# A change to a kernel

A Trainium2 kernel in raw Bass. Each change is traced through the code before it is run; then its result is given, and at the end why.

## The inputs

From the reference program:

~~~python
D_MODEL = 1024
BATCH = 1
SEQ = 1024
DEPTH = 2
EPS = 1e-6
D_ATT = D_MODEL // 2
D_HY = D_MODEL - D_ATT
ATT_HEADS = 4
ATT_V_DIM = D_ATT // ATT_HEADS
ATT_QK_DIM = ATT_V_DIM // 2
ROPE_DIM = ATT_QK_DIM // 4
ROPE_THETA = 500000.0
Q_BLOCK = 128
HY_SHORT_CONV = 3
HY_EMB_BANDS = 16
HY_EMB_DIM = 1 + 2 * HY_EMB_BANDS
HY_FILTER_FF = 64
HY_TARGET = 1e-2
HY_FAST_DECAY = 0.3
HY_SLOW_DECAY = 1.5
HY_MIN_DECAY = math.log(HY_TARGET) / HY_SLOW_DECAY
HY_MAX_DECAY = math.log(HY_TARGET) / HY_FAST_DECAY
IN_EVEN = 3 * D_ATT + 3 * D_HY
ML_HEADS = 4
ML_V_DIM = D_MODEL // ML_HEADS
ML_QK_DIM = ML_V_DIM // 2
ML_CHUNK = 128
SHORT_CONV = 3
ML_QK_W = 2 * ML_HEADS * ML_QK_DIM
IN_ODD = ML_QK_W + 2 * D_MODEL + 4 * ML_HEADS
N_GROUPS = 4
EXPERTS_PER_GROUP = 8
N_EXPERTS = N_GROUPS * EXPERTS_PER_GROUP
TOP_K = 2
D_EXPERT = D_MODEL // 2
MOE_BLOCK = 128
N_EVEN = (DEPTH + 1) // 2
N_ODD = DEPTH // 2
kernel_name = 'hybrid_diffattn_hyena_mlstm_hmoe_encoder'
~~~

The reference program's inputs, by name, type and shape:

~~~text
x: float32 [1, 1024, 1024]
mix_norm: float32 [2, 1024]
ffn_norm: float32 [2, 1024]
ev_w_in: float32 [1, 1024, 3072]
ev_q_norm: float32 [1, 64]
ev_k_norm: float32 [1, 64]
ev_lam_q1: float32 [1, 64]
ev_lam_k1: float32 [1, 64]
ev_lam_q2: float32 [1, 64]
ev_lam_k2: float32 [1, 64]
ev_subln: float32 [1, 128]
ev_hy_conv_w: float32 [1, 3, 1536]
ev_hy_conv_b: float32 [1, 1536]
ev_hy_f_w1: float32 [1, 33, 64]
ev_hy_f_b1: float32 [1, 64]
ev_hy_f_freq: float32 [1, 64]
ev_hy_f_w2: float32 [1, 64, 64]
ev_hy_f_b2: float32 [1, 64]
ev_hy_f_w3: float32 [1, 64, 1024]
ev_hy_skip: float32 [1, 512]
ev_w_out: float32 [1, 1024, 1024]
od_w_in: float32 [1, 1024, 3088]
od_conv_w: float32 [1, 3, 1024]
od_conv_b: float32 [1, 1024]
od_gate_b: float32 [1, 16]
od_out_norm: float32 [1, 1024]
od_w_out: float32 [1, 1024, 1024]
moe_wg: float32 [2, 1024, 4]
moe_bg: float32 [2, 4]
moe_we: float32 [2, 1024, 32]
moe_be: float32 [2, 32]
moe_w1: float32 [2, 32, 1024, 512]
moe_w3: float32 [2, 32, 1024, 512]
moe_w2: float32 [2, 32, 512, 1024]
~~~

## The kernel

This version passes the check below. Parts that the changes do not touch are left out, as marked.

~~~python
from contextlib import ExitStack
import numpy as np
import concourse.bass as bass
from concourse import mybir
F32 = mybir.dt.float32
I32 = mybir.dt.int32
ALU = mybir.AluOpType
ACT = mybir.ActivationFunctionType
AX = mybir.AxisListType.X
P = 128
D = 1024
T = 1024
NT = T // P
# ... lines 14 to 16 left out
AH = 4
DK = 64
DV = 128
ROPE = 16
NC = 2 * AH
HC = 512 // P
# ... lines 23 to 33 left out
NE = NG * EG
DE = 512
OVER = 15
NBLK = NE + OVER
# ... lines 38 to 50 left out
def build(nc, I, out):
    ctx = ExitStack()
    with ctx:
# ... lines 54 to 58 left out
        y_filled = nc.alloc_semaphore("y_filled")
# ... lines 60 to 75 left out
        def sb(stack, name, shape, dt=F32):
            return stack.enter_context(nc.sbuf_tensor(name, shape, dt))
        xs = nc.dram_tensor("x_scratch", (T, D), F32).ap()
        xn_d = nc.dram_tensor("xn_scratch", (T, D), F32).ap()
        so_d = nc.dram_tensor("sigmoid_o_scratch", (T, D), F32).ap()
        y_d = nc.dram_tensor("y_scratch", (NBLK * P, D), F32).ap()
        ring = sb(ctx, "ring", [P, RING, 4096])
        ident = sb(ctx, "ident", [P, P])
# ... lines 84 to 89 left out
        psum = ctx.enter_context(nc.psum_tensor("psum", [P, 8, 512], F32))
        def half_chunk(w, c0):
            return w[:, c0:c0 + HALF].rearrange("(k p) c -> p k c", p=P)
        def chunk_src(n):
            if n < S_HY:
                return half_chunk(I["ev_w_in"], 512 * (n - S_ATT))
            if n < S_OUT0:
                return half_chunk(I["ev_w_in"], 1536 + 512 * (2 - (n - S_HY)))
            if n < S_MOE0:
                return half_chunk(I["ev_w_out"], 512 * (n - S_OUT0))
            if S_ML <= n < S_OUT1:
                return half_chunk(I["od_w_in"], 512 * (n - S_ML))
            if S_OUT1 <= n < S_MOE1:
                return half_chunk(I["od_w_out"], 512 * (n - S_OUT1))
            layer, m = (0, n - S_MOE0) if n < S_ML else (1, n - S_MOE1)
            return expert_src(layer, m // 3, m % 3)
        def expert_src(layer, e, c):
            w = I[("moe_w1", "moe_w3", "moe_w2")[c]]
            rows = 1024 if c < 2 else 512
            r0 = (e + layer * NE) * rows
            return w[bass.ds(r0, rows), :].rearrange("(k p) c -> p k c", p=P)
# ... lines 111 to 127 left out
        def start_phase():
            (made,) = take(1)
            with nc.Block() as block:
                @block.sync
                def _(sp):
                    for t, name in ((ident, "c_ident"), (flip, "c_flip"), (ones, "c_ones"), (upper, "c_upper"),
                                    (cap_f, "c_cap_f"), (cap_b, "c_cap_b")):
                        sp.dma_start(t[:], I[name]).then_inc(consts_in, 16)
# ... lines 136 to 146 stand in the diff
            (gain_in, x_lo, x_hi, squared, mean_ok, root_ok, recip_ok, xn_ok, tr_lo, tr_hi, copied_lo,
             copied_hi, stored) = take(13)
            with ExitStack() as st:
                x_all = sb(st, f"x_all{name}", [P, NT, D])
                g_bc = sb(st, f"g_bc{name}", [P, D])
# ... lines 152 to 156 left out
                rows = src.rearrange("(j p) d -> p j d", p=P)
                with nc.Block() as block:
                    @block.sync
                    def _(sp):
                        sp.dma_start(x_all[:, 0:4, :], rows[:, 0:4, :]).then_inc(x_lo, 16)
                        sp.dma_start(x_all[:, 4:8, :], rows[:, 4:8, :]).then_inc(x_hi, 16)
                        sp.dma_start(g_bc[:], gain.partition_broadcast(P)).then_inc(gain_in, 16)
                        if store is not None:
                            for j in range(NT):
                                sp.wait_ge(xn_ok, j + 1)
                                sp.dma_start(store[j * P:(j + 1) * P, :], x_all[:, j, :]).then_inc(stored, 16)
                            sp.wait_ge(stored, 16 * NT)
                    @block.scalar
                    def _(act):
                        for j in range(NT):
# ... lines 172 to 174 left out
                            nc.scalar.activation(sq[:], x_all[:, j, :], ACT.Square,
                                                 accum_out=ss[:, j:j + 1]).then_inc(squared, 1)
                        act.wait_ge(mean_ok, 1)
                        nc.scalar.activation(sd[:], ms[:], ACT.Sqrt).then_inc(root_ok, 1)
                        for j in range(NT):
                            act.wait_ge(tr_lo, j + 1)
                            nc.scalar.copy(xnT[:, 0:4, j * P:(j + 1) * P],
# ... lines 182 to 184 left out
                    def _(dve):
                        def move(j):
                            dve.wait_ge(tr_hi, j + 1)
                            nc.vector.tensor_copy(xnT[:, 4:8, j * P:(j + 1) * P],
                                                  psum[:, 2 * (j % 4) + 1, :].rearrange("p (k t) -> p k t", k=4)
                                                  ).then_inc(copied_hi, 1)
# ... lines 191 to 196 left out
                        for j in range(NT):
# ... lines 198 to 200 left out
                            if j:
                                move(j - 1)
                        move(NT - 1)
                    @block.tensor
                    def _(pe):
                        for j in range(NT):
# ... lines 207 to 210 left out
                            for k in range(KD):
                                last = nc.tensor.transpose(
                                    psum[:, 2 * (j % 4) + k // 4, (k % 4) * P:(k % 4 + 1) * P],
                                    x_all[:, j, k * P:(k + 1) * P], ident[:])
# ... lines 215 to 217 left out
                end_phase()
        @phase
        def attention_project(qkT, v):
            (proj, qk_read, squared, summed, mean_ok, root_ok, normed, turned, qk_moved, v_copied, tab_in,
             chain) = take(12)
# ... lines 223 to 229 stand in the diff
                sin2 = sb(st, "sin2", [P, NT, ROPE])
                STEPS = 2 * NT
                with nc.Block() as block:
                    @block.sync
                    def _(sp):
                        sp.dma_start(gains[:, 0, :], I["ev_q_norm"].partition_broadcast(P)).then_inc(tab_in, 16)
                        sp.dma_start(gains[:, 1, :], I["ev_k_norm"].partition_broadcast(P)).then_inc(tab_in, 16)
                        sp.dma_start(cos2[:], I["c_cos2"]).then_inc(tab_in, 16)
                        sp.dma_start(sin2[:], I["c_sin2"]).then_inc(tab_in, 16)
                        refill(sp, S_ATT, S_HY, proj, NT)
                    @block.tensor
                    def _(pe):
                        def turn(i):
                            pe.wait_ge(normed, i + 1)
                            if i >= 2:
# ... lines 245 to 251 stand in the diff
                            if j == 0:
                                chunk_wait(pe, S_ATT + c)
                            if i >= 4:
                                if i - 4 < STEPS:
                                    pe.wait_ge(qk_read, i - 3)
                                else:
                                    pe.wait_ge(v_copied, i - 3 - STEPS)
                            for k in range(KD):
# ... lines 260 to 267 stand in the diff
                            act.wait_ge(turned, i + 1)
                            c, j = divmod(i, NT)
                            nc.scalar.copy(qkT[:, c, :, j * P:(j + 1) * P],
                                           psum[:, 4 + i % 2, :].rearrange("p (h t) -> p h t", h=AH)
                                           ).then_inc(qk_moved, 1)
                        for i in range(STEPS):
                            act.wait_ge(proj, i + 1)
                            if i >= 2:
                                act.wait_ge(summed, i - 1)
                            nc.scalar.activation(sq[:, i % 2, :], psum[:, i % 4, :], ACT.Square).then_inc(squared, 1)
# ... lines 278 to 302 stand in the diff
                            ).then_inc(qk_read, 1)
                            dve.wait_ge(qk_read, i + 1)
                            n = did(nc.vector.tensor_tensor(
                                q, q, gains[:, c, :].unsqueeze(1).broadcast_to([P, NC, DK]), ALU.mult))
                            dve.wait_ge(chain, n)
# ... lines 308 to 321 left out
                        for i in range(STEPS):
                            dve.wait_ge(squared, i + 1)
                            nc.vector.tensor_reduce(
                                stat[:, 2, i % 2, :], sq[:, i % 2, :].rearrange("p (n d) -> p n d", d=DK), AX, ALU.add
                            ).then_inc(summed, 1)
                            dve.wait_ge(summed, i + 1)
                            nc.vector.tensor_scalar(stat[:, 0, i % 2, :], stat[:, 2, i % 2, :], 1.0 / DK, EPS,
                                                    ALU.mult, ALU.add).then_inc(mean_ok, 1)
                            if i:
                                normalise(i - 1)
                        normalise(STEPS - 1)
# ... lines 333 to 345 stand in the diff
                lam = sb(st, "lam", [P, 4, DK])
# ... lines 347 to 392 stand in the diff
                        dve.wait_ge(lam_in, 64)
                        n = did(nc.vector.tensor_tensor(lp[:], lam[:, 0:2, :], lam[:, 2:4, :], ALU.mult))
                        dve.wait_ge(chain, n)
                        nc.vector.tensor_reduce(ls[:, 0:2], lp[:], AX, ALU.add).then_inc(lam_ok, 1)
                        dve.wait_ge(lam_ok, 2)
                        n = did(nc.vector.tensor_tensor(ls[:, 0:1], ls[:, 3:4], ls[:, 2:3], ALU.subtract))
                        dve.wait_ge(chain, n)
# ... lines 400 to 405 stand in the diff
                            n = did(nc.vector.reciprocal(r[:, b, :], l[:, b, :]))
                            dve.wait_ge(chain, n)
                            n = did(nc.vector.tensor_tensor(r[:, b, 1:2], r[:, b, 1:2], ls[:, 1:2], ALU.mult))
                            dve.wait_ge(chain, n)
# ... lines 410 to 471 stand in the diff
        def head_norm(name, o, heads, width, gain, post, gate, yT):
            (gain_in, gate_in0, gate_in1, squared, summed, mean_ok, root_ok, scaled, turned, copied,
             chain) = take(11)
            gate_in = (gate_in0, gate_in1)
            W = heads * width
            banks = W // 512
            with ExitStack() as st:
# ... lines 479 to 483 left out
                with nc.Block() as block:
                    @block.sync
                    def _(sp):
                        sp.dma_start(g_bc[:].rearrange("p (h w) -> p h w", w=gain.shape[-1]),
                                     gain.partition_broadcast(P)).then_inc(gain_in, 16)
                        if gate is not None:
                            for j in range(NT):
                                if j >= 2:
                                    sp.wait_ge(scaled, j - 1)
                                sp.dma_start(gt[:, j % 2, :], gate[j * P:(j + 1) * P, :]
                                             ).then_inc(gate_in[j % 2], 16)
                    @block.scalar
                    def _(act):
                        for j in range(NT):
                            if j >= 2:
                                act.wait_ge(summed, j - 1)
# ... lines 500 to 502 left out
                        for j in range(NT):
                            for b in range(banks):
                                act.wait_ge(turned, j * banks + b + 1)
                                nc.scalar.copy(yT[:, 4 * b:4 * b + 4, j * P:(j + 1) * P],
# ... lines 507 to 509 left out
                    def _(dve):
                        did = Tally(chain)
                        for j in range(NT):
                            dve.wait_ge(squared, j + 1)
                            nc.vector.tensor_reduce(ss[:, j, :], sq[:, j % 2, :].rearrange("p (h w) -> p h w", h=heads),
                                                    AX, ALU.add).then_inc(summed, 1)
                        dve.wait_ge(summed, NT)
# ... lines 517 to 523 left out
                        for j in range(NT):
                            for h in range(heads):
                                cols = slice(h * width, (h + 1) * width)
# ... lines 527 to 539 left out
                    def _(pe):
                        for j in range(NT):
                            pe.wait_ge(scaled, j + 1)
                            for b in range(banks):
# ... lines 544 to 546 left out
                                for k in range(4):
                                    last = nc.tensor.transpose(psum[:, n % 4, k * P:(k + 1) * P],
                                                               o[:, j, (4 * b + k) * P:(4 * b + k + 1) * P], ident[:])
                                last.then_inc(turned, 1)
                end_phase()
        @phase
        def out_phase(name, yT, s0, xsrc, xdst):
            (x_in, proj, added, stored) = take(4)
            with ExitStack() as st:
                x_all = sb(st, f"x_res{name}", [P, NT, D])
                rows = xsrc.rearrange("(j p) d -> p j d", p=P)
                dst = xdst.rearrange("(j p) d -> p j d", p=P)
                STEPS = 2 * NT
                with nc.Block() as block:
                    @block.sync
                    def _(sp):
                        sp.dma_start(x_all[:], rows).then_inc(x_in, 16)
                        refill(sp, s0, s0 + 2, proj, NT)
                    @block.scalar
                    def _(act):
                        for i in range(STEPS):
                            c, j = divmod(i, NT)
                            act.wait_ge(added, i + 1)
                            act.dma_start(dst[:, j, c * 512:(c + 1) * 512], x_all[:, j, c * 512:(c + 1) * 512]
                                             ).then_inc(stored, 16)
                        act.wait_ge(stored, 16 * STEPS)
                    @block.tensor
                    def _(pe):
                        for i in range(STEPS):
                            c, j = divmod(i, NT)
# ... lines 577 to 585 left out
                    def _(dve):
                        dve.wait_ge(x_in, 16)
                        for i in range(STEPS):
                            c, j = divmod(i, NT)
                            dve.wait_ge(proj, i + 1)
                            xp = x_all[:, j, c * 512:(c + 1) * 512]
                            nc.vector.tensor_tensor(xp, xp, psum[:, i % 8, :], ALU.add).then_inc(added, 1)
                end_phase()
        @phase
        def hyena_project(z, yT):
            (proj, padded, convolved, weights_in, edges, chain) = take(6)
            with ExitStack() as st:
# ... lines 598 to 601 left out
                STEPS = 3 * HC
                with nc.Block() as block:
                    @block.sync
                    def _(sp):
                        sp.dma_start(cw[:], I["hy_conv_w"]).then_inc(weights_in, 16)
                        sp.dma_start(cb[:], I["hy_conv_b"]).then_inc(weights_in, 16)
                        refill(sp, S_HY, S_OUT0, proj, HC)
                    @block.tensor
                    def _(pe):
                        for i in range(STEPS):
                            c, ct = divmod(i, HC)
# ... lines 613 to 616 left out
                            for half in range(2):
                                for k in range(KD):
                                    last = nc.tensor.matmul(psum[:, 2 * (i % 4) + half, :],
                                                            wide(S_HY + c)[:, k, ct * P:(ct + 1) * P],
                                                            xnT[:, k, half * 512:(half + 1) * 512],
# ... lines 622 to 624 left out
                    def _(act):
                        for i in range(STEPS):
                            act.wait_ge(proj, i + 1)
                            if i >= 2:
                                act.wait_ge(convolved, i - 1)
                            nc.scalar.copy(up[:, i % 2, 1:T + 1],
                                           psum[:, 2 * (i % 4):2 * (i % 4) + 2, :].rearrange("p a b -> p (a b)")
                                           ).then_inc(padded, 1)
                    @block.vector
                    def _(dve):
# ... lines 635 to 639 left out
                        for i in range(STEPS):
                            c, ct = divmod(i, HC)
# ... lines 642 to 659 left out
        def hyena_filter(z, zT, hs, hd, hinv):
            (tab_in, lin, argued, waved, filt, decayed, mixed, normed, turned, moved, skipped, chain,
             row_ok, summed, patched) = take(15)
            with ExitStack() as st:
# ... lines 664 to 683 left out
                with nc.Block() as block:
                    @block.sync
                    def _(sp):
                        for t, src in ((zp[:], I["c_positions"]), (w1[:], I["hy_w1"]), (w2[:], I["hy_w2"]),
                                       (w3[:], I["hy_w3"]), (fb[:], I["hy_fb"]), (tneg[:], I["c_tneg"]),
                                       (delta[:], I["c_delta"].partition_broadcast(P)), (skip[:], I["hy_skip"])):
                            sp.dma_start(t, src).then_inc(tab_in, 16)
                    @block.tensor
                    def _(pe):
                        def layer(w, x):
                            for half in range(2):
                                last = nc.tensor.matmul(psum[0:FF, half, :], w[:], x[:, half * 512:(half + 1) * 512],
                                                        start=True, stop=True)
                            last.then_inc(lin, 1)
                        def turn(n):
                            par, mt = divmod(n, NF)
                            if n >= 4:
                                pe.wait_ge(moved, n - 3)
                            for ct in range(HC):
                                t0 = par + 2 * mt * P
                                last = nc.tensor.transpose(psum[:, 4 + n % 4, ct * P:(ct + 1) * P],
                                                           z[:, ct, t0:t0 + 2 * P - 1:2], ident[:])
                            last.then_inc(turned, 1)
                        pe.wait_ge(tab_in, 16 * 8)
                        layer(w1, zp)
                        for n in range(4):
                            turn(n)
# ... lines 711 to 722 left out
                        for n in range(NT):
                            par, mt = divmod(n, NF)
                            t0 = par + 2 * mt * P
                            if n >= 2:
                                pe.wait_ge(summed, n - 1)
# ... lines 728 to 740 left out
                    def _(pool_e):
                        pool_e.wait_ge(patched, 2)
                        nc.gpsimd.memset(ab[0:1, 0, 1, :], 0.0).then_inc(mixed, 1)
                    @block.scalar
                    def _(act):
                        def size(n):
                            b = n % 2
                            act.wait_ge(summed, n + 1)
# ... lines 749 to 761 left out
                        for k in range(2):
                            act.wait_ge(argued, k + 1)
                            nc.scalar.activation(hdn[:], arg[:], ACT.Sin).then_inc(waved, 1)
                            for n in range(4 * k, 4 * k + 4):
                                act.wait_ge(turned, n + 1)
                                nc.scalar.copy(zT[:, n, :], psum[:, 4 + n % 4, :]).then_inc(moved, 1)
                        for ct in range(HC):
                            act.wait_ge(turned, NT)
                            nc.scalar.activation(z[:, ct, :], z[:, ct, :], ACT.Copy, scale=skip[:, ct:ct + 1]
                                                 ).then_inc(skipped, 1)
                        for n in range(NT):
                            if n >= 2:
                                act.wait_ge(summed, n - 1)
# ... lines 775 to 780 left out
                    def _(dve):
# ... lines 782 to 800 left out
                        for n in range(NT):
# ... lines 802 to 809 left out
                            nc.vector.tensor_tensor(hd[:, n, :], hf[:, b, :], hb[:, b, :], ALU.subtract).then_inc(summed, 1)
# ... lines 811 to 816 left out
        def hyena_forward(zT, hs, hd, Z):
# ... lines 818 to 820 left out
            with ExitStack() as st:
# ... lines 822 to 825 left out
                with nc.Block() as block:
                    @block.sync
                    def _(sp):
                        for n in range(PIECES):
                            if n >= BUFS:
                                sp.wait_ge(used, n - BUFS + 1)
                            sp.dma_start(tab[:, n % BUFS, :, :], I["c_dft"][n // 4, :, n % 4, :, :]
                                         ).then_inc(piece_ins[n % BUFS], 16)
# ... lines 834 to 862 left out
                    def _(act):
                        for n in range(PIECES):
                            act.wait_ge(zed, n + 1)
                            nc.scalar.copy(Z[:, n % 4, n // 4, :], psum[:, n % 4, :]).then_inc(copied, 1)
# ... lines 867 to 911 left out
        def hyena_inverse(z, Z, hinv, yT):
            (tab_a, tab_b, back, added, gated) = take(5)
            with ExitStack() as st:
                y = sb(st, "hy_y", [P, 2, 512])
                itab = xnT[:].rearrange("p k t -> p (k t)").rearrange("p (s k m) -> p s k m", s=4, k=NF)
                with nc.Block() as block:
                    @block.sync
                    def _(sp):
                        for par, got in ((0, tab_a), (1, tab_b)):
                            for s in (par, 2 + par):
                                sp.dma_start(itab[:, s, :, :], I["c_idft"][s]).then_inc(got, 16)
                    @block.tensor
                    def _(pe):
                        for i in range(2 * HC):
                            par, ct = divmod(i, HC)
                            pe.wait_ge(tab_b if par else tab_a, 32)
                            for n, (s, kt) in enumerate([(s, kt) for s in (par, 2 + par) for kt in range(NF)]):
                                last = nc.tensor.matmul(psum[:, i, :], Z[:, s, kt, ct * P:(ct + 1) * P],
                                                        itab[:, s, kt, :], start=(n == 0), stop=(n == 2 * NF - 1))
                            last.then_inc(back, 1)
# ... lines 932 to 944 left out
        def router(layer, row_of, gates, slots, ctrl):
            (tab_in, logit_ok, shifted, expd, picked, placed, marked, listed, chain) = take(9)
            with ExitStack() as st:
# ... lines 948 to 992 left out
                with nc.Block() as block:
                    @block.sync
                    def _(sp):
                        for dst, src in ((wr, I["r_w"][layer]), (br, I["r_b"][layer].partition_broadcast(P)),
                                         (cst, I["c_router"].partition_broadcast(P)), (tok, I["c_tok"])):
                            sp.dma_start(dst[:], src).then_inc(tab_in, 16)
                        sp.wait_ge(y_filled, 16 * (OVER * P // 640))
# ... lines 1000 to 1018 left out
                    def _(act):
                        act.wait_ge(shifted, 1)
                        nc.scalar.activation(ex[:], ex[:], ACT.Exp).then_inc(expd, 1)
                    @block.vector
                    def _(dve):
# ... lines 1024 to 1027 left out
                        def rows(a, n):
# ... lines 1029 to 1060 left out
                        dve.wait_ge(expd, 1)
# ... lines 1062 to 1124 left out
        def experts(layer, slots):
# ... lines 1126 to 1130 left out
            with ExitStack() as st:
# ... lines 1132 to 1150 left out
                with nc.Block() as block:
                    @block.sync
                    def _(sp):
                        def one(i, b, e, first, last):
# ... lines 1155 to 1165 left out
                            sp.dma_start(y_d[bass.ds(e * P, P), :], y[:, b, :]).then_inc(put[b], 16)
# ... lines 1167 to 1233 left out
                    def _(act):
                        def move_x(b, e):
                            act.wait_ge(x_lo, e + 1)
                            nc.scalar.copy(xgT[:, b, 0:4, :], quarter(0)).then_inc(xt_lo, 1)
                        def one(i, b, e, first, last):
# ... lines 1239 to 1247 left out
                            nc.scalar.copy(y[:, b, 0:512], psum[:, 5, :]).then_inc(ye_lo, 1)
# ... lines 1249 to 1275 left out
        def overflow(layer, slots, ctrl):
# ... lines 1277 to 1279 left out
            with ExitStack() as st:
# ... lines 1281 to 1298 left out
                with nc.Block() as block:
                    @block.sync
                    def _(sp):
                        def one(i):
# ... lines 1303 to 1309 left out
                            sp.dma_start(y_d[bass.ds((i + NE) * P, P), :], y[:]).then_inc(put, 16)
# ... lines 1311 to 1354 left out
                    def _(act):
                        def one(i):
                            act.wait_ge(x_turned, i + 1)
                            nc.scalar.copy(xgT[:, 0:4, :], quarter(0)).then_inc(xt_lo, 1)
                            act.wait_ge(h_ok, i + 1)
                            nc.scalar.activation(act_h[:], psum[:, 2, :], ACT.Silu).then_inc(silu_ok, 1)
                            act.wait_ge(y_ok, i + 1)
                            nc.scalar.copy(y[:, 0:512], psum[:, 5, :]).then_inc(ye_lo, 1)
                        run(act, one)
# ... lines 1364 to 1377 left out
        def combine(layer, row_of, gates, dst):
            (x_in, first_ok, done, stored) = take(4)
            got, got_base = gather_in, list(gathered)
            with ExitStack() as st:
# ... lines 1382 to 1384 left out
                rows = xs.rearrange("(j p) d -> p j d", p=P)
                drows = dst.rearrange("(j p) d -> p j d", p=P)
                with nc.Block() as block:
                    @block.sync
                    def _(sp):
                        sp.dma_start(x_all[:], rows).then_inc(x_in, 16)
                        for j in range(NT):
                            sp.wait_ge(done, j + 1)
                            sp.dma_start(drows[:, j, :], x_all[:, j, :]).then_inc(stored, 16)
                        sp.wait_ge(stored, 16 * NT)
# ... lines 1395 to 1433 left out
        def ml_project(qkT, kn, vA, G):
# ... lines 1435 to 1437 left out
            with ExitStack() as st:
# ... lines 1439 to 1446 left out
                with nc.Block() as block:
                    @block.sync
                    def _(sp):
                        sp.dma_start(cw[:], I["ml_conv_w"]).then_inc(weights_in, 16)
                        sp.dma_start(cb[:], I["ml_conv_b"]).then_inc(weights_in, 16)
                        sp.dma_start(gw[:], I["ml_gate_w"]).then_inc(weights_in, 16)
                        for c in range(6):
                            sp.wait_ge(proj, 4 * (c + 1) if c < 2 else 8 * c)
                            load_chunk(sp, S_ML + c + RING)
# ... lines 1456 to 1492 left out
                    def _(act):
                        def silu(i):
                            act.wait_ge(convolved, i + 1)
                            nc.scalar.activation(qkT[:, i, :], acc[:, i % 2, :], ACT.Silu).then_inc(silued, 1)
# ... lines 1497 to 1506 left out
                        for s in range(END):
# ... lines 1508 to 1521 left out
                            else:
                                nc.scalar.copy(G[:, j, :], bank[:, 0:4 * GROWS]).then_inc(evac, 1)
# ... lines 1524 to 1551 left out
        def ml_gates(G, cols, colb, apr):
            (bias_in, rows_ok, shifted, sized, expd, logd, ready, powered, turned, moved, flipped, diag_ok,
             chain) = take(13)
            with ExitStack() as st:
# ... lines 1556 to 1564 left out
                with nc.Block() as block:
                    @block.sync
                    def _(sp):
                        sp.dma_start(gb[:], I["ml_gate_b"]).then_inc(bias_in, 16)
                    @block.tensor
                    def _(pe):
# ... lines 1571 to 1586 left out
                        last.then_inc(turned, 1)
# ... lines 1588 to 1595 left out
                    def _(act):
# ... lines 1597 to 1599 left out
                        nc.scalar.activation(KW, KW, ACT.Exp, scale=-1.0).then_inc(expd, 1)
                        act.wait_ge(expd, 1)
                        nc.scalar.activation(KW, KW, ACT.Ln, bias=1.0).then_inc(logd, 1)
                        act.wait_ge(shifted, 2)
                        nc.scalar.activation(ap[:], ap[:], ACT.Exp).then_inc(expd, 1)
                        nc.scalar.activation(WI, WI, ACT.Exp).then_inc(powered, 1)
                        nc.scalar.activation(ENM, ENM, ACT.Exp, scale=-1.0).then_inc(powered, 1)
                        nc.scalar.activation(KW, KW, ACT.Exp).then_inc(powered, 1)
                    @block.vector
                    def _(dve):
# ... lines 1610 to 1642 left out
                        dve.wait_ge(expd, 2)
# ... lines 1644 to 1646 left out
                        dve.wait_ge(turned, 1)
# ... lines 1648 to 1661 left out
        def ml_scan(qkT, kn, vA, cols, colb, apr, hs):
            (s_ok, qc_ok, v_ok, cc_ok, e_ok, w_ok, scw_ok, t_ok, num_ok, h_ok, c_ok, kw_ok, den_ok,
             chain) = take(14)
            with ExitStack() as st:
                C = sb(st, "ml_state", [P, 2 * MH, MVA])
                e0 = sb(st, "ml_exponent", [P, 2, P])
                wT = sb(st, "ml_weight", [P, 2, P])
# ... lines 1669 to 1681 left out
                with nc.Block() as block:
                    @block.tensor
                    def _(pe):
                        def scores(u):
# ... lines 1686 to 1699 left out
                        def values(u):
# ... lines 1701 to 1719 left out
                    def _(act):
# ... lines 1721 to 1728 left out
                        for u in range(UNITS):
# ... lines 1730 to 1732 left out
                            nc.scalar.activation(wT[:, u % 2, :], e0[:, u % 2, :], ACT.Exp).then_inc(w_ok, 1)
                            inter(u)
                    @block.gpsimd
                    def _(pool_e):
                        for u in range(STATED):
                            c, d, h, gi, n, col = unit(u)
                            if u >= 2:
                                pool_e.wait_ge(cc_ok, u - 1)
                            nc.gpsimd.tensor_scalar(kw[:, u % 2, :], kn[:, n, h * P:(h + 1) * P], col(3), None,
                                                    ALU.mult).then_inc(kw_ok, 1)
# ... lines 1743 to 1808 left out
        with ExitStack() as mixer:
            yT = sb(mixer, "yT", [P, KD, T])
            with ExitStack() as att:
                qkT = sb(att, "qkT", [P, 2, AH, T])
# ... lines 1813 to 1832 left out
        with ExitStack() as ml:
            qkT = sb(ml, "ml_qkT", [P, 8, T])
# ... lines 1835 to 1851 left out
                def _(sp):
                    for n in range(RING):
                        sp.wait_ge(chunk_in[n], 16 * issued[n])
# ... lines 1855 to 1949 left out
~~~

## The check

Each version is built for the chip and then run in the instruction-level simulator with its race detector on. The run must end, and the outputs must be finite and agree with the reference within bounds. A version can fail by a data race, a semaphore race, a deadlock, NaN or inf, wrong values, a read of memory that it has not written, or a refusal by the build. The simulator fills memory that was never written with NaN and refuses most reads of bytes that still belong to an earlier tile. The race detector takes semaphore waits and drains, with what follows from them, as order. Queue order serves between TensorE's matmuls and transposes, except in the row-tile case below; on another engine it does not order a compute instruction's write after an earlier compute instruction's read, whatever the distance. It also counts as data races, when nothing orders them, two engines on one PSUM bank and 32-partition quadrant, reads included; two matmuls from different row tiles of one tiling mode into one bank and quadrant; and two Pool instructions in which different Q7 cores both read or both write the same 16 partitions, the cores being counted from each operand's start partition. A wait on an engine's compute instruction covers its earlier compute instructions. Most reads of SBUF or PSUM bytes last written under another tensor's name are refused, padding included.

## Change 1, to the kernel above

~~~diff
--- before.py
+++ after.py
@@ -136,11 +136,6 @@
                     for n in range(RING):
                         load_chunk(sp, n)
                     sp.wait_ge(consts_in, 6 * 16)
-                @block.scalar
-                def _(act):
-                    for n in range(OVER * P // 640):
-                        act.dma_start(y_d[NE * P + 640 * n:NE * P + 640 * (n + 1), :], I["x"][0:640, :]
-                                      ).then_inc(y_filled, 16)
             end_phase()
         @phase
         def norm_phase(name, src, gain, store):
@@ -223,7 +218,7 @@
             with ExitStack() as st:
                 sq = sb(st, "sq_qk", [P, 2, 512])
                 stat = sb(st, "stat_qk", [P, 3, 2, NC])
-                qn = sb(st, "qn", [P, 2, 512])
+                qn = sb(st, "qn", [P, 3, 512])
                 rot = sb(st, "rot", [P, NC, ROPE])
                 gains = sb(st, "qk_gains", [P, 2, DK])
                 cos2 = sb(st, "cos2", [P, NT, ROPE])
@@ -245,7 +240,7 @@
                                 pe.wait_ge(qk_moved, i - 1)
                             for h in range(AH):
                                 last = nc.tensor.transpose(psum[:, 4 + i % 2, h * P:(h + 1) * P],
-                                                           qn[:, i % 2, h * P:(h + 1) * P], ident[:])
+                                                           qn[:, i % 3, h * P:(h + 1) * P], ident[:])
                             last.then_inc(turned, 1)
                         for i in range(3 * NT):
                             c, j = divmod(i, NT)
@@ -260,8 +255,8 @@
                                 last = nc.tensor.matmul(psum[:, i % 4, :], xnT[:, k, j * P:(j + 1) * P],
                                                         wide(S_ATT + c)[:, k, :], start=(k == 0), stop=(k == KD - 1))
                             last.then_inc(proj, 1)
-                            if 1 <= i <= STEPS:
-                                turn(i - 1)
+                            if 2 <= i <= STEPS + 1:
+                                turn(i - 2)
                     @block.scalar
                     def _(act):
                         def move(i):
@@ -278,25 +273,25 @@
                             act.wait_ge(mean_ok, i + 1)
                             nc.scalar.activation(stat[:, 1, i % 2, :], stat[:, 0, i % 2, :], ACT.Sqrt,
                                                  scale=(64.0 if i < NT else 1.0)).then_inc(root_ok, 1)
-                            if i >= 2:
-                                move(i - 2)
-                        move(STEPS - 2)
+                            if i >= 3:
+                                move(i - 3)
+                        move(STEPS - 3)
                         for j in range(NT):
                             act.wait_ge(proj, STEPS + j + 1)
                             nc.scalar.copy(v[:, j, :], psum[:, (STEPS + j) % 4, :]).then_inc(v_copied, 1)
-                            if j == 0:
-                                move(STEPS - 1)
+                            if j < 2:
+                                move(STEPS - 2 + j)
                     @block.vector
                     def _(dve):
                         did = Tally(chain)
                         def normalise(i):
                             c, j = divmod(i, NT)
-                            q = qn[:, i % 2, :].rearrange("p (n d) -> p n d", d=DK)
+                            q = qn[:, i % 3, :].rearrange("p (n d) -> p n d", d=DK)
                             dve.wait_ge(root_ok, i + 1)
                             n = did(nc.vector.reciprocal(stat[:, 2, i % 2, :], stat[:, 1, i % 2, :]))
                             dve.wait_ge(chain, n)
-                            if i >= 2:
-                                dve.wait_ge(turned, i - 1)
+                            if i >= 3:
+                                dve.wait_ge(turned, i - 2)
                             nc.vector.tensor_tensor(
                                 q, psum[:, i % 4, :].rearrange("p (n d) -> p n d", d=DK),
                                 stat[:, 2, i % 2, :].unsqueeze(2).broadcast_to([P, NC, DK]), ALU.mult
@@ -333,13 +328,12 @@
                 end_phase()
         @phase
         def attention(qkT, v, o):
-            (scored, maxed, max_neg, expd, comb, turned, wt_lo, wt_hi, summed, o_copied, lam_in, lam_ok,
+            (scored, max_neg, expd, comb, turned_lo, turned_hi, wt_lo, wt_hi, summed, o_copied, lam_in, lam_ok,
              chain) = take(13)
             with ExitStack() as st:
                 pr = sb(st, "probs", [P, 2, 2, T])
                 w = sb(st, "attn_w", [P, 2, T])
                 wT = sb(st, "attn_wT", [P, 2, NT, P])
-                mx = sb(st, "row_max", [P, 2, 2])
                 nmx = sb(st, "neg_max", [P, 2, 2])
                 l = sb(st, "row_sum", [P, 2, 2])
                 r = sb(st, "row_recip", [P, 2, 2])
@@ -347,46 +341,66 @@
                 lp = sb(st, "lam_prod", [P, 2, DK])
                 ls = sb(st, "lam_sum", [P, 4])
                 STEPS = AH * NT
+                LAG = 2
+                TB, OB = 6, 7
+                def pair(u):
+                    b = 2 * (u % 3)
+                    return psum[:, b:b + 2, :].rearrange("p a b -> p (a b)")
                 with nc.Block() as block:
                     @block.sync
                     def _(sp):
                         for n, name in enumerate(("ev_lam_q1", "ev_lam_q2", "ev_lam_k1", "ev_lam_k2")):
                             sp.dma_start(lam[:, n, :], I[name].partition_broadcast(P)).then_inc(lam_in, 16)
+                        for n in range(OVER * P // 640):
+                            sp.dma_start(y_d[NE * P + 640 * n:NE * P + 640 * (n + 1), :], I["x"][0:640, :]
+                                         ).then_inc(y_filled, 16)
                     @block.tensor
                     def _(pe):
+                        def scores(u):
+                            i, c = divmod(u, 2)
+                            h, j = divmod(i, NT)
+                            if u >= 3:
+                                pe.wait_ge(expd, u - 2)
+                            rows = slice(c * DK, (c + 1) * DK)
+                            for half in range(2):
+                                last = nc.tensor.matmul(psum[:, 2 * (u % 3) + half, :],
+                                                        qkT[rows, 0, h, j * P:(j + 1) * P],
+                                                        qkT[rows, 1, h, half * 512:(half + 1) * 512],
+                                                        start=True, stop=True)
+                            last.then_inc(scored, 1)
+                        def turn(i, half):
+                            if half == 0:
+                                pe.wait_ge(comb, i + 1)
+                                if i:
+                                    pe.wait_ge(wt_hi, i)
+                            else:
+                                pe.wait_ge(wt_lo, i + 1)
+                            for k in range(4):
+                                last = nc.tensor.transpose(psum[:, TB, k * P:(k + 1) * P],
+                                                           w[:, i % 2, (4 * half + k) * P:(4 * half + k + 1) * P],
+                                                           ident[:])
+                            last.then_inc(turned_hi if half else turned_lo, 1)
                         def values(i):
                             h, j = divmod(i, NT)
-                            pe.wait_ge(comb, i + 1)
+                            pe.wait_ge(wt_hi, i + 1)
                             if i:
-                                pe.wait_ge(wt_lo, i)
-                                pe.wait_ge(wt_hi, i)
+                                pe.wait_ge(o_copied, i)
                             for k in range(NT):
-                                last = nc.tensor.transpose(psum[:, 4 + k // 4, (k % 4) * P:(k % 4 + 1) * P],
-                                                           w[:, i % 2, k * P:(k + 1) * P], ident[:])
-                            last.then_inc(turned, 1)
-                            pe.wait_ge(wt_lo, i + 1)
-                            pe.wait_ge(wt_hi, i + 1)
-                            if i >= 2:
-                                pe.wait_ge(o_copied, i - 1)
-                            for k in range(NT):
-                                last = nc.tensor.matmul(psum[:, 6 + i % 2, 0:DV], wT[:, i % 2, k, :],
+                                last = nc.tensor.matmul(psum[:, OB, (i % 2) * DV:(i % 2 + 1) * DV], wT[:, i % 2, k, :],
                                                         v[:, k, h * DV:(h + 1) * DV], start=(k == 0), stop=(k == NT - 1))
                             last.then_inc(summed, 1)
-                        for i in range(STEPS):
-                            h, j = divmod(i, NT)
-                            if i:
-                                pe.wait_ge(expd, 2 * i)
-                            for half in range(2):
-                                for c in range(2):
-                                    rows = slice(c * DK, (c + 1) * DK)
-                                    last = nc.tensor.matmul(psum[:, 2 * c + half, :],
-                                                            qkT[rows, 0, h, j * P:(j + 1) * P],
-                                                            qkT[rows, 1, h, half * 512:(half + 1) * 512],
-                                                            start=True, stop=True)
-                            last.then_inc(scored, 1)
-                            if i:
-                                values(i - 1)
-                        values(STEPS - 1)
+                        for i in range(STEPS + LAG):
+                            late = i - LAG
+                            if late >= 0:
+                                turn(late, 0)
+                            if i < STEPS:
+                                scores(2 * i)
+                            if late >= 0:
+                                turn(late, 1)
+                            if i < STEPS:
+                                scores(2 * i + 1)
+                            if late >= 0:
+                                values(late)
                     @block.vector
                     def _(dve):
                         did = Tally(chain)
@@ -400,6 +414,13 @@
                         lam_init = 0.8 - 0.6
                         n = did(nc.vector.tensor_scalar(ls[:, 1:2], ls[:, 0:1], -lam_init, None, ALU.add))
                         dve.wait_ge(chain, n)
+                        def row_max(u):
+                            i, c = divmod(u, 2)
+                            dve.wait_ge(scored, u + 1)
+                            if u >= 4:
+                                dve.wait_ge(expd, u - 3)
+                            nc.vector.tensor_reduce(nmx[:, i % 2, c:c + 1], pair(u), AX, ALU.max, negate=True
+                                                    ).then_inc(max_neg, 1)
                         def combine(i):
                             b = i % 2
                             dve.wait_ge(expd, 2 * i + 2)
@@ -410,62 +431,56 @@
                             n = did(nc.vector.tensor_scalar(pr[:, b, 1, :], pr[:, b, 1, :], r[:, b, 1:2], None, ALU.mult))
                             dve.wait_ge(chain, n)
                             if i >= 2:
-                                dve.wait_ge(turned, i - 1)
+                                dve.wait_ge(turned_hi, i - 1)
                             nc.vector.scalar_tensor_tensor(out=w[:, b, :], in0=pr[:, b, 0, :], scalar=r[:, b, 0:1],
                                                            in1=pr[:, b, 1, :], op0=ALU.mult, op1=ALU.add
                                                            ).then_inc(comb, 1)
                         def move(i):
-                            dve.wait_ge(turned, i + 1)
+                            dve.wait_ge(turned_hi, i + 1)
                             if i >= 2:
                                 dve.wait_ge(summed, i - 1)
-                            nc.vector.tensor_copy(wT[:, i % 2, 4:8, :].rearrange("p k t -> p (k t)"), psum[:, 5, :]
+                            nc.vector.tensor_copy(wT[:, i % 2, 4:8, :].rearrange("p k t -> p (k t)"), psum[:, TB, :]
                                                   ).then_inc(wt_hi, 1)
-                        for i in range(STEPS):
-                            dve.wait_ge(scored, i + 1)
-                            if i >= 2:
-                                dve.wait_ge(max_neg, i - 1)
-                            for c in range(2):
-                                n = did(nc.vector.tensor_reduce(
-                                    mx[:, i % 2, c:c + 1], psum[:, 2 * c:2 * c + 2, :].rearrange("p a b -> p (a b)"),
-                                    AX, ALU.max))
-                            dve.wait_ge(chain, n)
-                            if i >= 2:
-                                dve.wait_ge(expd, 2 * i - 2)
-                            nc.vector.tensor_scalar(nmx[:, i % 2, :], mx[:, i % 2, :], -1.0, None, ALU.mult
-                                                    ).then_inc(max_neg, 1)
-                            if i:
-                                move(i - 1)
-                            combine(i)
-                        move(STEPS - 1)
+                        for i in range(STEPS + LAG):
+                            if i < STEPS:
+                                row_max(2 * i)
+                            if 1 <= i <= STEPS:
+                                combine(i - 1)
+                            if i >= LAG:
+                                move(i - LAG)
+                            if i < STEPS:
+                                row_max(2 * i + 1)
                     @block.scalar
                     def _(act):
                         act.wait_ge(lam_ok, 1)
                         nc.scalar.activation(ls[:, 2:4], ls[:, 0:2], ACT.Exp).then_inc(lam_ok, 1)
+                        def expo(u):
+                            i, c = divmod(u, 2)
+                            act.wait_ge(max_neg, u + 1)
+                            if i >= 2:
+                                act.wait_ge(comb, i - 1)
+                            nc.scalar.activation(pr[:, i % 2, c, :], pair(u), ACT.Exp, bias=nmx[:, i % 2, c:c + 1],
+                                                 accum_out=l[:, i % 2, c:c + 1]).then_inc(expd, 1)
                         def move(i):
-                            act.wait_ge(turned, i + 1)
+                            act.wait_ge(turned_lo, i + 1)
                             if i >= 2:
                                 act.wait_ge(summed, i - 1)
-                            nc.scalar.copy(wT[:, i % 2, 0:4, :].rearrange("p k t -> p (k t)"), psum[:, 4, :]
+                            nc.scalar.copy(wT[:, i % 2, 0:4, :].rearrange("p k t -> p (k t)"), psum[:, TB, :]
                                            ).then_inc(wt_lo, 1)
                         def keep(i):
                             h, j = divmod(i, NT)
                             act.wait_ge(summed, i + 1)
-                            nc.scalar.copy(o[:, j, h * DV:(h + 1) * DV], psum[:, 6 + i % 2, 0:DV]).then_inc(o_copied, 1)
-                        for i in range(STEPS):
-                            act.wait_ge(max_neg, i + 1)
-                            if i >= 2:
-                                act.wait_ge(comb, i - 1)
-                            for c in range(2):
-                                nc.scalar.activation(pr[:, i % 2, c, :],
-                                                     psum[:, 2 * c:2 * c + 2, :].rearrange("p a b -> p (a b)"), ACT.Exp,
-                                                     bias=nmx[:, i % 2, c:c + 1], accum_out=l[:, i % 2, c:c + 1]
-                                                     ).then_inc(expd, 1)
-                            if i:
-                                move(i - 1)
-                            if i >= 2:
-                                keep(i - 2)
-                        move(STEPS - 1)
-                        keep(STEPS - 2)
+                            nc.scalar.copy(o[:, j, h * DV:(h + 1) * DV], psum[:, OB, (i % 2) * DV:(i % 2 + 1) * DV]
+                                           ).then_inc(o_copied, 1)
+                        for i in range(STEPS + LAG):
+                            if i >= LAG:
+                                move(i - LAG)
+                            if i < STEPS:
+                                expo(2 * i)
+                            if i >= LAG + 1:
+                                keep(i - LAG - 1)
+                            if i < STEPS:
+                                expo(2 * i + 1)
                         keep(STEPS - 1)
                 end_phase()
         @phase
~~~

### Trace

1. The hunks, in order.
 - `start_phase`: the scalar block that fills the tail of `y_d` and increments `y_filled` goes.
 - `qn`: from 2 slots to 3, that is +2 KiB per partition.
 - PE in `attention_project`: `turn` reads `qn[:, i % 3]` and runs two steps late; banks 4 and 5 are unchanged.
 - ACT there: `move` lags three steps, with a new tail.
 - DVE there: `normalise` uses `i % 3` and waits `turned` at i-2.
 - `attention`: semaphores are renamed, `mx` is dropped, and `pair(u)` covers banks 2*(u%3) and the next one. TB=6 and OB=7. The `y_d` fill moves to `sp`.
 - PE, DVE and ACT in `attention` become lagged pipelines over units u = 2i+c.

2. `y_filled`. OVER*P//640 = 1920/640 = 3 DMAs, so the total is 48. The router's `sp.wait_ge(y_filled, 16 * (OVER * P // 640))` asks for 48, the full sum, so no partial count can meet it. The filled rows start at NE*P; printed writers of `y_d` are `experts` (rows e*P, from its own DMAs) and `overflow`, both after the router. `attention` precedes the first router, and the second router's 48 stands already. `lam_in` is a separate semaphore, and 64 is the total of its four DMAs. The source is 640 rows of the input `x`, the same as before. `start_phase` keeps its `consts_in` wait on `sp`. The removed block had no wait inside it.

3. Slots of `qn`. `normalise(i)` writes slot i%3, last read by `turn(i-3)`, whose completion brings `turned` to i-2. The line `dve.wait_ge(turned, i - 2)` for i >= 3 is exact. For i=3 it asks 1, and i=0..2 use fresh slots. `turn(i)` waits `normed` i+1 and then reads i%3. The rest of `normalise` is partly left out; the printed part works through the view `q`. On space, the project's scratch is about sq 4 KiB + qn 6 KiB plus small tables, whereas `attention`, opened beside the same qkT and v, holds pr 16 + w 8 + wT 8 KiB. The extra 2 KiB is therefore not the peak.

4. Banks 4 and 5. `turn(i)` waits `qk_moved` i-1, that is `move(i-2)`, the last reader of bank 4+i%2. `move(i)` waits `turned` i+1. Projection i still waits `qk_read` i-3 before reusing bank i%4, and `normalise` reads that bank only after `root_ok`, hence after the Square. No two engines meet there.

5. Can the lag stop the project? First trips: PE issues proj 0 and 1, then proj 2 and `turn(0)`, which needs `normed` 1. DVE runs `normalise(0)` in its trip 1, needing `squared` 2 and thus proj 2 increments; these exist. Middle i=8: `turn(6)` needs `normed` 7 (DVE trip 7) and `qk_moved` 5 (`move(4)`, ACT trip 7, needing `turned` 5 from PE trip 6). Square 7 needs only proj 7. All of these lie behind.
 Tail: PE trip 16 runs `turn(14)`, needing `qk_moved` 13, which is `move(12)` in ACT trip 15. Trip 17 runs `turn(15)`, needing `normed` 16 and `qk_moved` 14. The latter is `move(STEPS - 3)` = `move(13)`, issued after the ACT loop and waiting `turned` 14 from PE trip 15. ACT then takes v copy 0 (proj 17), `move(14)` (`turned` 15 from trip 16), v copy 1 (proj 18) and `move(15)` (`turned` 16 from trip 17). PE trip 20 waits `v_copied` 1. Moves number 13+1+2 = 16 and turns run for 2..17, also 16. There is no cycle.

6. Names in `attention`: thirteen names are unpacked from `take(13)`. `tensor_reduce(..., negate=True)` reads PSUM fp32 over two contiguous banks as before and writes a [P,1] SBUF fp32 column. If `negate` negates the maximum, `nmx` = -max directly, the bias Exp needs. The Trainium skill does not say anything on that argument; it has the form of a builder option for exactly this, and a small doubt remains.

7. Score banks. Unit u writes banks 2*(u%3) and +1. `pe.wait_ge(expd, u - 2)` for u >= 3 is Exp of u-3, the last reader of those banks. That Exp waited `max_neg` u-2, so the DVE read is finished too. Units u and u+3 have opposite c, hence row tiles 0..63 against 64..127 in one bank; PSUM in the Trainium skill says different row tiles may not enter one bank together. Could they? The `expd` wait follows the first unit's `scored`, so they are ordered. Neighbouring units use different banks. DVE and ACT both read `pair(u)`: `act.wait_ge(max_neg, u + 1)` separates them, as two engines reading one bank also collide.

8. Bank 6. `turn(i,0)` waits `comb` i+1 and `wt_hi` i (DVE read of i-1). ACT `move(i)` waits `turned_lo` i+1, reads, and raises `wt_lo`. `turn(i,1)` waits `wt_lo` i+1 and overwrites; DVE waits `turned_hi` i+1. The chain is strictly serial. The low half reaches wT 0:4 and the high half wT 4:8, right for k = 0..7.

9. Bank 7. Both halves of 128 columns share it, so the start of group i clears bits for the whole bank. Group i-1 is complete, and `pe.wait_ge(o_copied, i)` says `keep(i-1)` has read it, so neither the bits nor a bank collision matters. For i=0 there is nothing earlier in the phase. `values(i)` waits `wt_hi` i+1, and `wt_lo` i+1 was waited in `turn(i,1)`.

10. SBUF reuse.
 - `nmx[i%2, c]` repeats every four units: `dve.wait_ge(expd, u - 3)` is Exp u-4.
 - `pr` and `l`: Exp waits `comb` i-1, i.e. `combine(i-2)`, whose earlier DVE reads that wait covers.
 - `r[b]`: `combine(i)` waits `expd` 2i+2, whose Exp had waited `comb` i-1, so the old read is ordered.
 - `w[b]`: `turned_hi` i-1 is `turn(i-2,1)`, after its low half on PE.
 - `wT`: both movers wait `summed` i-1, i.e. `values(i-2)`.
 Every read follows a write in the same tile.

11. Deadlock in `attention`. The lambda handshake is unchanged, DVE then ACT then DVE.
 - i=0: scores 0,1; maxima 0,1; Exps 0,1.
 - i=1: scores 2 waits nothing, scores 3 wants `expd` 1. DVE takes max 2, `combine(0)` (`expd` 2), max 3. ACT takes Exps 2,3.
 - i=2: `turn(0,0)` wants `comb` 1; scores 4 wants `expd` 2. ACT `move(0)` wants `turned_lo` 1 and frees `turn(0,1)`. Max 4 wants `scored` 5; `combine(1)` wants `expd` 4, done in ACT trip 1. DVE `move(0)` wants `turned_hi` 1. Scores 5 wants `expd` 3. Exp 4 wants `comb` 1. `values(0)` wants `wt_hi` 1. All met.
 - i=3: `turn(1,0)` wants `comb` 2 and `wt_hi` 1; scores 6 wants `expd` 4; scores 7 wants `expd` 5, Exp 4. `combine(2)` wants `expd` 6 (Exp 5) and `turned_hi` 1. `values(1)` wants `o_copied` 1, from `keep(0)` in ACT trip 3, after Exp 6, which needs only max 6 and `comb` 2.

12. A middle trip i=10 has the same offsets: `turn(8,0)` wants `comb` 9 from DVE trip 9, ACT `move(8)` wants `summed` 7 from PE trip 9, and `values(8)` wants `o_copied` 8 from `keep(7)` in ACT trip 10. Tail with STEPS=32: i=32 runs `combine(31)` (`expd` 64, Exp 63 in trip 31), turns and moves of 30, `keep(29)`. i=33 runs turns and moves of 31, then ACT `keep(30)`, giving `o_copied` 31 for `values(31)`; the final `keep(31)` follows. Each of 32 items is handled once on each engine.

13. Forecast. The riskiest access is scores u+3 into banks of unit u from the other row tile, closed by `pe.wait_ge(expd, u - 2)`; next is the serial sharing of bank 6, closed by `wt_lo` and `wt_hi`. No fault was found; residual doubt lies in `negate` and the left-out lines. The version is expected to pass.

Verdict before the run: it passes the check (chance of passing: 90 in 100).

### Result

The version passed the check.

## Why change 1 passed

A near version failed with a data race:

~~~text
PsumBankConflict: PSUM bank conflict (core 0): PE WRITE(psum) and the earlier Activation READ(psum) both use PSUM bank 7, partitions 0-31, and nothing orders them: the earlier instruction is Activation instruction #84 and engine PE is only synchronized with Activation instructions through #82.
Prior Instruction I-2518 : ACT TensorCopy wait:S[phase_sem8]>=1 out=[dt.float32@yT_set+4096:[[8192, 128], [1, 128]]] in=[dt.float32@psum_set+3584:[[4096, 128], [1, 128]]]  update:S[phase_sem9]++1
[cut]
~~~

From that version to this one:

~~~diff
--- before.py
+++ after.py
@@ -384,6 +384,6 @@
                             h, j = divmod(i, NT)
                             pe.wait_ge(wt_hi, i + 1)
-                            if i >= 2:
-                                pe.wait_ge(o_copied, i - 1)
+                            if i:
+                                pe.wait_ge(o_copied, i)
                             for k in range(NT):
                                 last = nc.tensor.matmul(psum[:, OB, (i % 2) * DV:(i % 2 + 1) * DV], wT[:, i % 2, k, :],
~~~

The tightest place is bank 7. Both output halves now live there: `psum[:, OB, (i % 2) * DV:(i % 2 + 1) * DV]`, with `OB` = 7. `values(i)` writes one half while `keep(i-1)` may still read the other. The columns differ, but the check and the PSUM page of the Trainium skill count two engines in one bank and quadrant as a conflict whatever the address; that rule decides.

The line that keeps it right is `pe.wait_ge(o_copied, i)` under `if i:`. It makes `keep(i-1)` finish before `values(i)` starts. `keep(i)` then waits `summed` i+1.

The near version waited `o_copied` i-1, and only for i >= 2, so `values(1)` had no such wait. Its message shows an ACT read of psum_set+3584, which is 7*512, with a wait of 1: that fits `keep(0)`. The PE write is likely `values(1)`; its instruction is cut. PE was synchronized through #82 while the read was #84.

In the kernel before the change, `6 + i % 2` gave alternate groups separate banks, so the same older wait was enough. The wait does not deadlock: `keep(0)` comes in ACT trip 3, after unit 6's Exp, and needs only `values(0)` from PE trip 2.

On a chip. No chip run of this version is shown, and a pass in the simulator leaves that open.

The trace in hindsight. The forecast was right. Step 9 decided it: it closed bank 7 with `o_copied` i, the line that the near version lacks, though step 13 named the score banks as riskiest.

Step 5 is false in "Square 7 needs only proj 7": Square 7 waits `proj` 8, the count from projection 7, and also `summed` 6. Step 12 is false in "`summed` 7 from PE trip 9": that is `values(6)`, issued in PE trip 8. Neither moves the verdict.

Step 6 rested on a guess about `negate`; the pass shows that the values agree in the simulator. The parts of `normalise` left out in step 3 raised no failure either.

To carry over. When two accumulators that had their own PSUM banks are packed into one bank, check that the writer waits for the previous group's reader, not the one two groups back, even where the columns are disjoint.
